# A change to a kernel

A Trainium2 kernel in Tile. Each change is traced through the code before it is run; then its result is given, and at the end why.

## The inputs

From the reference program:

~~~python
D_MODEL = 1024
BATCH = 1
SEQ = 1024
DEPTH = 1
N_HEADS = 16
N_KV_GROUPS = 2
HEADS_PER_GROUP = N_HEADS // N_KV_GROUPS
HEAD_DIM = 64
NSA_WIDTH = N_HEADS * HEAD_DIM
KV_WIDTH = N_KV_GROUPS * HEAD_DIM
CMP_BLOCK = 32
CMP_STRIDE = 16
CMP_HIDDEN = 256
SEL_BLOCK = 64
N_SELECT = 8
WINDOW = 512
Q_BLOCK = 128
CONV_WIDTH = D_MODEL
CONV_KERNEL = 31
REL_BUCKETS = 32
REL_MAX_DIST = 128
EPS = 1e-6
MASK_VALUE = -1e30
FORCE_SCORE = 1e6
IN_WIDTH = NSA_WIDTH + 6 * KV_WIDTH + 3 * N_HEADS + NSA_WIDTH + 3 * CONV_WIDTH + 2 * D_MODEL
kernel_name = "hybrid_conformer_conv_nsa_gated_block"
_first_inputs = setup_inputs
_narrow_inputs = setup_inputs
~~~

The reference program's inputs, by name, type and shape:

~~~text
x: float32 [1, 1024, 1024]
norm_in_g: float32 [1, 1024]
w_in: float32 [1, 1024, 7984]
pos_ck: float32 [1, 32, 64]
w_ck1: float32 [1, 2048, 256]
w_ck2: float32 [1, 256, 64]
pos_cv: float32 [1, 32, 64]
w_cv1: float32 [1, 2048, 256]
w_cv2: float32 [1, 256, 64]
rel_bias: float32 [32, 16]
conv_w: float32 [1, 31, 1024]
conv_b: float32 [1, 1024]
conv_ln_g: float32 [1, 1024]
conv_ln_b: float32 [1, 1024]
w_conv_proj: float32 [1, 1024, 1024]
w_nsa_proj: float32 [1, 1024, 1024]
w_out: float32 [1, 1024, 1024]
norm_f_g: float32 [1024]
~~~

## The kernel

This version passes the check below. Parts that the changes do not touch are left out, as marked.

~~~python
from contextlib import ExitStack
import concourse.bass as bass
import concourse.tile as tile
from concourse import mybir
from concourse.masks import make_identity
from concourse._compat import with_exitstack
F32 = mybir.dt.float32
F32R = mybir.dt.float32r
AF = mybir.ActivationFunctionType
ALU = mybir.AluOpType
AX = mybir.AxisListType
PSUM = bass.MemoryType.PSUM
DRAM = bass.MemoryType.DRAM
P = 128
S = 1024
D = 1024
KT = D // P
NB = S // P
HALF = 512
NH = 16
HG = 8
DK = 64
NC = 63
TAPS = 31
EPS = 1e-6
BIG = 1e30
FORCE = 1e6
GONE = -3e6
TINY = 2.0 ** -126
C_Q = 0
C_KC = 1024
C_VC = 1152
C_KS = 1280
C_VS = 1408
C_KW = 1536
C_VW = 1664
C_ZN = 1840
C_GA = 2864
C_GB = 3888
C_ZC = 4912
C_MG = 5936
K_EDGE = 0
K_ROW = 384
K_KEEP = 385
K_ADD = 449
K_COLS = 513
LOW = -1000000
@with_exitstack
def hybrid_block(ctx, tc, x, norm_in_g, w_in, pos_ck, w_ck1, w_ck2, pos_cv, w_cv1, w_cv2,
# ... lines 50 to 52 left out
    x, w_in, out = x[0], w_in[0], out[0]
    def f(ap):
        return ap.bitcast(F32)
    def sub_low(eng, low, full, high):
        eng.tensor_tensor(low, full, f(high), op=ALU.subtract)
    const = ctx.enter_context(tc.tile_pool(name="const", bufs=1))
    big = ctx.enter_context(tc.tile_pool(name="big", bufs=1))
    wp = ctx.enter_context(tc.tile_pool(name="wp", bufs=2))
    dram = ctx.enter_context(tc.tile_pool(name="dram", bufs=1, space=DRAM))
    ident = const.tile([P, P], F32, name="ident")
    make_identity(nc, ident)
    ones = const.tile([P, P], F32, name="ones")
    nc.vector.memset(ones, 1.0)
    cs = const.tile([P, K_COLS], F32, name="cs")
    gates = const.tile([P, NB, 48], F32, name="gates")
    vec = const.tile([P, KT, 40], F32, name="vec")
    V_G, V_CB, V_LG, V_LB, V_CW = 0, 1, 2, 3, 4
    kca = const.tile([P, 2, DK], F32R, name="kca")
    kcb = const.tile([P, 2, DK], F32R, name="kcb")
    vcm = const.tile([P, 2, 2, P], F32R, name="vcm")
    QD = dram.tile([2, D, S], F32, name="QD")
    KD = dram.tile([2, 2, P, S], F32, name="KD")
    VD = dram.tile([2, 2, S, 192], F32, name="VD")
    ZD = dram.tile([D, S], F32, name="ZD")
    YD = dram.tile([2, D, S], F32, name="YD")
    GD = dram.tile([2 * D, S], F32, name="GD")
    OD = dram.tile([2, D, S], F32, name="OD")
    MD = dram.tile([D, S], F32, name="MD")
    TD = dram.tile([NH, P, 384], F32, name="TD")
    KP = 4
    def load_w(src):
        raw = wp.tile([P, KP, P], F32, tag="raw", name="raw", bufs=3)
        nc.sync.dma_start(raw, src.rearrange("(k p) n -> p k n", p=P))
        return raw
    def split_w(src, kq):
        raw = load_w(src[kq * KP * P:(kq + 1) * KP * P, :])
        wh = wp.tile([P, KP, P], F32R, tag="wh", name="wh", bufs=3)
        wl = wp.tile([P, KP, P], F32R, tag="wl", name="wl", bufs=3)
        nc.scalar.activation(wh, raw, AF.Copy)
        sub_low(nc.gpsimd, wl, raw, wh)
        return wh, wl
    def mm_tile(src, acts, mk):
        pss = [mk(), mk()]
        for kq in range(KT // KP):
            wh, wl = split_w(src, kq)
            for hf in range(2):
                mh, ml = acts[0][hf], acts[1][hf]
                for k in range(KP):
                    kk = kq * KP + k
                    nc.tensor.matmul(pss[hf], wh[:, k, :], mh[:, kk, :], start=(kk == 0), stop=False)
                    nc.tensor.matmul(pss[hf], wh[:, k, :], ml[:, kk, :], start=False, stop=False)
                    nc.tensor.matmul(pss[hf], wl[:, k, :], mh[:, kk, :], start=False, stop=(kk == KT - 1))
        return pss
    def rsqrt_mean(pool, ss, n, w, tag):
        v = pool.tile([P, w], F32, tag=f"{tag}v", name=f"{tag}v")
        s = pool.tile([P, w], F32, tag=f"{tag}s", name=f"{tag}s")
        y = pool.tile([P, w], F32, tag=f"{tag}y", name=f"{tag}y")
        parts = ss if isinstance(ss, list) else [ss]
        pw = w // len(parts)
        for j, part in enumerate(parts):
# ... lines 113 to 120 left out
    def big_pair():
        return [[big.tile([P, KT, HALF], F32R, tag=f"b{part}{hf}", name="act") for hf in range(2)]
                for part in range(2)]
    hT = big_pair()
    with ExitStack() as c1:
        pp = c1.enter_context(tc.tile_pool(name="pp", bufs=8, space=PSUM))
        def bank():
            return pp.tile([P, HALF], F32, tag="mm", name="mm")
        with ExitStack() as c0:
            p0 = c0.enter_context(tc.tile_pool(name="p0", bufs=1))
            xts = []
            for t in range(NB):
                xt = p0.tile([P, D], F32, tag="xt", name="xt", bufs=8)
                (nc.sync if t % 2 == 0 else nc.scalar).dma_start(xt, x[t * P:(t + 1) * P])
                xts.append(xt)
            rows = p0.tile([P, D], F32, name="rows")
# ... lines 137 to 147 left out
            bk = p0.tile([32, 384], F32, name="bk")
            rb = p0.tile([32, NH], F32, name="rb")
# ... lines 150 to 153 left out
            tv = p0.tile([NH, 384], F32, name="tv")
# ... lines 155 to 157 left out
            for hf in range(2):
                ss = p0.tile([P, 4], F32, tag="ss", name="ss", bufs=2)
                for j in range(4):
                    sq = p0.tile([P, D], F32, tag="sq", name="sq", bufs=2)
# ... lines 162 to 173 left out
        pc = c1.enter_context(tc.tile_pool(name="pc", bufs=1, reuse_waits="tile"))
        st = c1.enter_context(tc.tile_pool(name="st", bufs=2, reuse_waits="tile"))
        cv = pc.tile([P, KT, S], F32, name="cv")
        csum = pc.tile([P, S], F32, name="csum")
# ... lines 178 to 197 left out
        def pump(n):
            while n > 0 and taps:
                try:
                    next(taps[0])
                    n -= 1
                except StopIteration:
                    taps.pop(0)
        def project(col, evac, n=6):
            for hf, ps in enumerate(mm_tile(w_in[:, col:col + P], hT, bank)):
                evac(hf, ps)
            pump(n)
        def glu_pair(c0):
            us = []
            for ct in (c0, c0 + 1):
                u = pc.tile([P, TAPS - 1 + S], F32, tag="u", name="u", bufs=3)
                nc.gpsimd.memset(u[:, 0:TAPS - 1], 0.0)
                sg = st.tile([P, S], F32, tag="sg", name="sg", bufs=2)
                def ev_b(hf, ps):
                    nc.scalar.activation(sg[:, hf * HALF:(hf + 1) * HALF], ps, AF.Sigmoid)
                def ev_a(hf, ps):
                    o = TAPS - 1 + hf * HALF
                    nc.vector.tensor_tensor(u[:, o:o + HALF], ps, sg[:, hf * HALF:(hf + 1) * HALF], op=ALU.mult)
# ... lines 220 to 224 left out
        with ExitStack() as c2:
            cp = c2.enter_context(tc.tile_pool(name="cp", bufs=1, reuse_waits="tile"))
            w2s = []
            hidT = []
            for br, (col, pos, w1, w2) in enumerate(((C_KC, pos_ck, w_ck1, w_ck2), (C_VC, pos_cv, w_cv1, w_cv2))):
                w2t = cp.tile([P, 2, DK], F32, tag="w2t", name="w2t", bufs=2)
                nc.sync.dma_start(w2t, w2[0].rearrange("(l p) n -> p l n", p=P))
                prow = cp.tile([P, P], F32, tag="prow", name="prow", bufs=2)
# ... lines 233 to 236 left out
                posT = cp.tile([P, 16], F32, tag="posT", name="posT", bufs=2)
                nc.vector.tensor_copy(posT, pt[:, 0:16])
                xg = [cp.tile([P, 512], F32, tag=f"xg{g}", name="xg") for g in range(2)]
                def ev_x(hf, ps, xg=xg):
                    for g in range(2):
                        for s in range(2):
                            src = ps[g * DK:(g + 1) * DK, :].rearrange("p (m s) -> p m s", s=2)[:, :, s]
                            nc.scalar.activation(xg[g][s * DK:(s + 1) * DK, hf * 256:(hf + 1) * 256], src, AF.Copy)
                project(col, ev_x)
                xp = cp.tile([P, 16, P], F32, tag="xp", name="xp")
# ... lines 247 to 255 left out
                for q in range(4):
                    w1t = cp.tile([P, 4, 256], F32, tag="w1t", name="w1t", bufs=2)
# ... lines 258 to 261 left out
                sgh = cp.tile([P, 256], F32, tag="sgh", name="sgh", bufs=2)
# ... lines 263 to 267 left out
                if br == 0:
                    w2d = cp.tile([P, 2, P], F32, name="w2d")
                    for e in range(2):
                        nc.vector.tensor_copy(w2d[:, :, e * DK:(e + 1) * DK], w2t)
                    ht = cp.tile([P, 2, P], F32, name="ht")
# ... lines 273 to 284 left out
                else:
                    nc.vector.memset(f(vcm), 0.0)
                    for g in range(2):
                        hv = cp.tile([P, 2, P], F32, tag="hv", name="hv", bufs=2)
                        nc.gpsimd.memset(hv, 0.0)
                        for e in range(2):
                            nc.vector.tensor_copy(
                                hv[:, :, e * DK:e * DK + NC],
                                tp[:, 0:256].rearrange("p (j c) -> p j c", j=2)[:, :, g * NC:(g + 1) * NC])
                        vp = bank()
                        for j in range(2):
                            nc.tensor.matmul(vp[:, 0:DK], hv[:, j, :], w2t[:, j, :], start=(j == 0), stop=(j == 1))
                        for e in range(2):
                            r = slice(e * DK, (e + 1) * DK)
                            h0 = e * DK
                            l0 = DK - h0
                            nc.scalar.activation(vcm[r, g, e, h0:h0 + DK], vp[r, 0:DK], AF.Copy)
                            sub_low(nc.vector, vcm[r, g, e, l0:l0 + DK], vp[r, 0:DK], vcm[r, g, e, h0:h0 + DK])
        def ev_k(br):
            def ev(hf, ps):
                kh = st.tile([P, HALF], F32R, tag="eh", name="eh", bufs=2)
                kl = st.tile([P, HALF], F32R, tag="el", name="el", bufs=2)
                nc.scalar.activation(kh, ps, AF.Copy)
                sub_low(nc.vector, kl, ps, kh)
                sl = slice(hf * HALF, (hf + 1) * HALF)
                nc.sync.dma_start(KD[br, 0, :, sl], f(kh))
                nc.sync.dma_start(KD[br, 1, :, sl], f(kl))
            return ev
# ... lines 313 to 315 left out
        with ExitStack() as c2:
            cp = c2.enter_context(tc.tile_pool(name="cpv", bufs=1, reuse_waits="tile"))
            NV = 304
            raw = cp.tile([P, KT, NV], F32, name="rawv")
            wvh = cp.tile([P, KT, NV], F32R, name="wvh")
            wvl = cp.tile([P, KT, NV], F32R, name="wvl")
# ... lines 322 to 325 left out
            for t in range(NB):
                ps = bank()
                tk = slice(t * P, (t + 1) * P)
                tq = slice(t % 4 * P, (t % 4 + 1) * P)
                for k in range(KT):
                    hh, hl = (hT[part][t // 4][:, k, tq] for part in range(2))
                    nc.tensor.matmul(ps[:, 0:NV], hh, wvh[:, k, :], start=(k == 0), stop=False)
                    nc.tensor.matmul(ps[:, 0:NV], hh, wvl[:, k, :], start=False, stop=False)
                    nc.tensor.matmul(ps[:, 0:NV], hl, wvh[:, k, :], start=False, stop=(k == KT - 1))
                nc.scalar.activation(gates[:, t, :], ps[:, 256:NV], AF.Sigmoid)
                vt = st.tile([P, 4, 192], F32R, tag="vt", name="vt", bufs=2)
                pv = ps[:, 0:256].rearrange("p (a d) -> p a d", a=4)
                nc.scalar.activation(vt[:, :, 0:DK], pv, AF.Copy)
                nc.scalar.activation(vt[:, :, 2 * DK:3 * DK], pv, AF.Copy)
                sub_low(nc.vector, vt[:, :, DK:2 * DK], pv, vt[:, :, 0:DK])
                for br in range(2):
                    for g in range(2):
                        nc.sync.dma_start(VD[g, br, tk, :], f(vt[:, 2 * br + g, :]))
                pump(2)
        glu_pair(4)
        for t in range(KT):
            if t == 4:
                glu_pair(6)
            def ev_q(hf, ps):
                qh = st.tile([P, HALF], F32R, tag="eh", name="eh", bufs=2)
                ql = st.tile([P, HALF], F32R, tag="el", name="el", bufs=2)
                nc.scalar.activation(qh, ps, AF.Copy, scale=-DK ** -0.5)
                nc.vector.scalar_tensor_tensor(ql, ps, -DK ** -0.5, f(qh), op0=ALU.mult, op1=ALU.subtract)
                sl = slice(hf * HALF, (hf + 1) * HALF)
                nc.sync.dma_start(QD[0, t * P:(t + 1) * P, sl], f(qh))
                nc.sync.dma_start(QD[1, t * P:(t + 1) * P, sl], f(ql))
            project(C_Q + t * P, ev_q)
        for t in range(KT):
            def ev_zn(hf, ps):
                zs = st.tile([P, HALF], F32, tag="zs", name="zs", bufs=2)
                nc.scalar.activation(zs, ps, AF.Sigmoid)
                nc.vector.tensor_tensor(zs, ps, zs, op=ALU.mult)
                nc.sync.dma_start(ZD[t * P:(t + 1) * P, hf * HALF:(hf + 1) * HALF], zs)
            project(C_ZN + t * P, ev_zn, 8)
        pump(10 ** 6)
        lnp = c1.enter_context(tc.tile_pool(name="lnp", bufs=1, reuse_waits="tile"))
        mu = lnp.tile([P, S], F32, name="mu")
        for hf in range(2):
# ... lines 369 to 372 left out
        vsum = lnp.tile([P, S], F32, name="vsum")
        for k in range(KT):
            nc.vector.tensor_tensor(cv[:, k, :], cv[:, k, :], mu, op=ALU.subtract)
            sq = lnp.tile([P, S], F32, tag="sq", name="sq", bufs=2) if k else vsum
# ... lines 377 to 380 left out
        for hf in range(2):
            nc.tensor.matmul(pvs[hf], ones, vsum[:, hf * HALF:(hf + 1) * HALF], start=True, stop=True)
        rs = rsqrt_mean(lnp, pvs, D, S, "l")
        for k in range(KT):
            sg = st.tile([P, S], F32, tag="sg", name="sg", bufs=2)
# ... lines 386 to 391 left out
        for t in range(KT):
            def ev_zc(hf, ps):
                sl = slice(hf * HALF, (hf + 1) * HALF)
                zs = st.tile([P, HALF], F32, tag="zs", name="zs", bufs=2)
                nc.scalar.activation(zs, ps, AF.Sigmoid)
                nc.vector.tensor_tensor(zs, ps, zs, op=ALU.mult)
                nc.vector.tensor_tensor(zs, zs, cv[:, t, sl], op=ALU.mult)
                yh = st.tile([P, HALF], F32R, tag="eh", name="eh", bufs=2)
                yl = st.tile([P, HALF], F32R, tag="el", name="el", bufs=2)
                nc.scalar.activation(yh, zs, AF.Copy)
                sub_low(nc.vector, yl, zs, yh)
                nc.sync.dma_start(YD[0, t * P:(t + 1) * P, sl], f(yh))
                nc.sync.dma_start(YD[1, t * P:(t + 1) * P, sl], f(yl))
            project(C_ZC + t * P, ev_zc)
    pf = ctx.enter_context(tc.tile_pool(name="pf", bufs=2, space=PSUM))
    def fbank():
        return pf.tile([P, HALF], F32, tag="f", name="fb")
    with ExitStack() as c3:
        psS = c3.enter_context(tc.tile_pool(name="psS", bufs=3, space=PSUM))
        psT = c3.enter_context(tc.tile_pool(name="psT", bufs=2, space=PSUM))
        psO = c3.enter_context(tc.tile_pool(name="psO", bufs=1, space=PSUM))
        gp = c3.enter_context(tc.tile_pool(name="gp", bufs=1, reuse_waits="tile"))
        ap = c3.enter_context(tc.tile_pool(name="ap", bufs=2, reuse_waits="tile"))
        sp = c3.enter_context(tc.tile_pool(name="sp", bufs=2, reuse_waits="tile"))
        def merge_gates():
            for j in range(2 * KT):
                for hf, ps in enumerate(mm_tile(w_in[:, C_MG + j * P:C_MG + (j + 1) * P], hT, fbank)):
                    sl = slice(hf * HALF, (hf + 1) * HALF)
                    mg = ap.tile([P, HALF], F32, tag="mg", name="mg", bufs=1)
                    nc.scalar.activation(mg, ps, AF.Copy)
                    nc.sync.dma_start(GD[j * P:(j + 1) * P, sl], mg)
                yield
        filler = merge_gates()
        def fill(n):
            with tc.high_priority(offset=LOW):
                for _ in range(n):
                    next(filler, None)
        for g in range(2):
            K = {}
            V = {}
            for br in range(2):
                ka = gp.tile([P, S], F32R, tag=f"ka{br}", name="ka")
                kb = gp.tile([P, S], F32R, tag=f"kb{br}", name="kb")
                for part in range(2):
                    src = KD[br, part, g * DK:(g + 1) * DK, :]
                    nc.sync.dma_start(f(ka[part * DK:(part + 1) * DK, :]), src)
                    nc.sync.dma_start(f(kb[(1 - part) * DK:(2 - part) * DK, :]), src)
                vt = gp.tile([P, NB, 192], F32R, tag=f"v{br}", name="v")
                nc.sync.dma_start(f(vt), VD[g, br].rearrange("(c p) n -> p c n", p=P))
                K[br] = (ka, kb)
                V[br] = vt
            bt = gp.tile([P, HG, 256], F32, tag="bt", name="bt")
            for h8 in range(HG):
                row = TD[g * HG + h8].rearrange("p n -> (p n)")
                nc.sync.dma_start(bt[:, h8, :], row[127:127 + P * 383].rearrange("(p n) -> p n", n=383)[:, 0:256])
            bc = gp.tile([P, HG, 72], F32, tag="bc", name="bc")
            nc.gpsimd.memset(bc[:, :, 0:56], 0.0)
            nc.gpsimd.tensor_copy(bc[:, :, 56:72], bt.rearrange("p h (e s) -> p h e s", s=16)[:, :, :, 15])
            def select(qp):
                q = sp.tile([P, HG, 256], F32R, tag="q", name="q", bufs=2)
                for part in range(2):
                    nc.sync.dma_start(
                        f(q[part * DK:(part + 1) * DK]),
                        QD[part, g * 512:(g + 1) * 512, qp * 256:(qp + 1) * 256].rearrange("(h d) n -> d h n", h=HG))
                pcs, masks = [], []
                for b in range(2):
                    i = 2 * qp + b
                    cn = 8 * i + 7
                    sc = psS.tile([P, HALF], F32, tag="s", name="sb").rearrange("p (h c) -> p h c", h=HG)
                    for h8 in range(HG):
                        lhs = q[:, h8, b * P:(b + 1) * P]
                        nc.tensor.matmul(sc[:, h8, :], lhs, kca[:, g, :], start=True, stop=False)
                        nc.tensor.matmul(sc[:, h8, :], lhs, kcb[:, g, :], start=False, stop=True)
                    lt = sp.tile([P, HG, DK], F32, tag="lt", name="lt", bufs=2)
                    pcm = sp.tile([P, HG, DK], F32, tag="pcm", name="pcm", bufs=2)
                    nc.gpsimd.memset(pcm, 0.0)
                    L = lt[:, :, 0:cn]
                    nc.vector.tensor_tensor(L, sc[:, :, 0:cn], bc[:, :, 65 - 8 * i:72], op=ALU.add)
                    mn = sp.tile([P, HG], F32, tag="mn", name="mn")
                    nc.vector.tensor_reduce(mn, L, axis=AX.X, op=ALU.min)
                    nc.vector.tensor_tensor(L, L, mn.unsqueeze(2).broadcast_to([P, HG, cn]), op=ALU.subtract)
                    nc.scalar.activation(L, L, AF.Exp, scale=-1.0)
                    sm = sp.tile([P, HG], F32, tag="sm", name="sm")
                    nc.vector.tensor_reduce(sm, L, axis=AX.X, op=ALU.add)
                    nc.vector.tensor_scalar(sm, sm, 1e-30, None, op0=ALU.max)
                    rc = sp.tile([P, HG], F32, tag="rc", name="rc")
# ... lines 478 to 480 left out
                    if i < 4:
                        rg = sp.tile([P, HG], F32, tag="rg", name="rg")
                        if i == 0:
                            nc.vector.scalar_tensor_tensor(rg, rc, cs[:, K_ROW:K_ROW + 1], gc,
                                                           op0=ALU.mult, op1=ALU.mult)
                        else:
                            nc.vector.tensor_tensor(rg, rc, gc, op=ALU.mult)
                        nc.vector.tensor_tensor(pcm[:, :, 0:cn], L, rg.unsqueeze(2).broadcast_to([P, HG, cn]), op=ALU.mult)
                    else:
                        nc.vector.tensor_tensor(L, L, rc.unsqueeze(2).broadcast_to([P, HG, cn]), op=ALU.mult)
                        nc.vector.scalar_tensor_tensor(L, L, TINY, L, op0=ALU.is_ge, op1=ALU.mult)
                        nc.gpsimd.tensor_tensor(pcm[:, :, 0:cn], L, gc.unsqueeze(2).broadcast_to([P, HG, cn]), op=ALU.mult)
                        ih = sp.tile([P, 68], F32, tag="ih", name="ih")
                        nc.gpsimd.memset(ih, 0.0)
                        nc.vector.tensor_reduce(ih[:, 1:1 + cn], L.rearrange("p h c -> p c h"), axis=AX.X, op=ALU.add)
                        im = sp.tile([P, 16], F32, tag="im", name="im")
                        nc.vector.tensor_reduce(im, ih[:, 1:65].rearrange("p (j w) -> p j w", w=4), axis=AX.X, op=ALU.add)
# ... lines 498 to 501 left out
                        m8 = sp.tile([P, 8], F32, tag="m8", name="m8")
                        nc.vector.max(m8, im)
                        rp = sp.tile([P, 16], F32, tag="rp", name="rp")
                        nc.vector.match_replace(rp, m8, im, GONE)
                        msk = sp.tile([P, 16], F32, tag="msk", name="msk", bufs=4)
                        nc.vector.tensor_scalar(msk, rp, 0.5 * (GONE - FORCE), BIG, op0=ALU.is_gt, op1=ALU.mult)
                    pcs.append(pcm)
                    masks.append(msk)
                pch, pcl = [], []
                for hp2 in range(2):
                    tp = psT.tile([P, HALF], F32, tag="t", name="tb")
                    for hq in range(2):
                        hp = 2 * hp2 + hq
                        for b in range(2):
                            nc.tensor.transpose(tp[:, (2 * hq + b) * P:(2 * hq + b + 1) * P],
                                                pcs[b][:, 2 * hp:2 * hp + 2, :].rearrange("p h c -> p (h c)"), ident)
                    th = sp.tile([P, HALF], F32R, tag="pch", name="pch", bufs=3)
                    tl = sp.tile([P, HALF], F32R, tag="pcl", name="pcl", bufs=3)
# ... lines 520 to 524 left out
            def scores(q, h8, b, qp, br, msk):
# ... lines 526 to 532 left out
                elif n == 640:
                    cuts = [384, 256]
                else:
                    cuts = [HALF, n - HALF]
                pt = ap.tile([P, S if br == 0 else 640], F32, tag=f"p{br}", name="p", bufs=3)
                ac = ap.tile([P, 4], F32, tag="ac", name="ac", bufs=8)
                lhs = q[:, h8, b * P:(b + 1) * P]
                pieces = []
                o = 0
                for w in cuts:
                    s = psS.tile([P, HALF], F32, tag="s", name="sb")
                    ks = slice(first * P + o, first * P + o + w)
                    nc.tensor.matmul(s[:, 0:w], lhs, ka[:, ks], start=True, stop=False)
                    nc.tensor.matmul(s[:, 0:w], lhs, kb[:, ks], start=False, stop=True)
                    fw = min(max(far - o, 0), w)
                    if fw:
# ... lines 549 to 555 left out
                    if fw < w:
                        if br == 0 and i >= 4:
                            cm = ap.tile([P, P], F32, tag="cm", name="cm", bufs=3)
# ... lines 559 to 576 left out
            def softmax(parts, h8, qp, br):
                sm = ap.tile([P, 2], F32, tag="smx", name="smx", bufs=4)
                rc = ap.tile([P, 2], F32, tag="rcx", name="rcx", bufs=4)
                for b, (pt, n, mn) in enumerate(parts):
                    nc.scalar.activation(pt[:, 0:n], pt[:, 0:n], AF.Exp, bias=mn, scale=-1.0, accum_out=sm[:, b:b + 1])
                nc.vector.tensor_scalar(sm, sm, 1e-30, None, op0=ALU.max)
                nc.vector.reciprocal(rc, sm)
                gcol = (1 + br) * NH + g * HG + h8
                for b, (pt, n, mn) in enumerate(parts):
                    nc.gpsimd.tensor_scalar(pt[:, 0:n], pt[:, 0:n], rc[:, b:b + 1],
                                            gates[:, 2 * qp + b, gcol:gcol + 1], op0=ALU.mult, op1=ALU.mult)
            def weigh(O, parts, e, qp, br, last):
                lo = [0 if br == 0 else max(0, 2 * qp + b - 4) for b in range(2)]
                units = []
                for c in range(lo[0], 2 * qp + 2):
                    bs = [b for b in range(2) if lo[b] <= c <= 2 * qp + b]
                    units.append((c, bs))
                units.sort(key=lambda u: len(u[1]))
                banks, cur, used = [], [], 0
                for u in units:
                    if used + len(u[1]) > 4:
                        banks.append(cur)
                        cur, used = [], 0
                    cur.append((u, used))
                    used += len(u[1])
                banks.append(cur)
                for bi, bk in enumerate(banks):
                    tp = psT.tile([P, HALF], F32, tag="t", name="tb")
                    w = 0
                    for (c, bs), o in bk:
                        for j, b in enumerate(bs):
                            k0 = (c - lo[b]) * P
                            nc.tensor.transpose(tp[:, (o + j) * P:(o + j + 1) * P], parts[b][0][:, k0:k0 + P], ident)
                        w = (o + len(bs)) * P
                    th = ap.tile([P, HALF], F32R, tag="th", name="th", bufs=2)
                    tl = ap.tile([P, HALF], F32R, tag="tl", name="tl", bufs=2)
                    nc.scalar.activation(th[:, 0:w], tp[:, 0:w], AF.Copy)
                    sub_low(nc.vector, tl[:, 0:w], tp[:, 0:w], th[:, 0:w])
                    for ui, ((c, bs), o) in enumerate(bk):
                        lhs = V[br][:, c, e * DK:e * DK + P]
                        dst = O[:, e * 256 + bs[0] * P:e * 256 + (bs[-1] + 1) * P]
                        sl = slice(o * P, (o + len(bs)) * P)
                        end = last and bi == len(banks) - 1 and ui == len(bk) - 1
                        nc.tensor.matmul(dst, lhs, th[:, sl], start=False, stop=False)
                        nc.tensor.matmul(dst, lhs, tl[:, sl], start=False, stop=end)
            def attend(qp, sel):
                q, masks, pch, pcl = sel
                for hp in range(HG // 2):
                    fr = slice(g * 512 + hp * P, g * 512 + (hp + 1) * P)
                    tk = slice(qp * 256, (qp + 1) * 256)
                    zt = ap.tile([P, 256], F32, tag="zt", name="zt", bufs=2)
                    nc.sync.dma_start(zt, ZD[fr, tk])
                    O = psO.tile([P, HALF], F32, tag="o", name="ob")
                    for e in range(2):
                        h8 = 2 * hp + e
                        parts = {}
                        for br in (1, 0):
                            parts[br] = [scores(q, h8, b, qp, br, masks[b]) for b in range(2)]
                            softmax(parts[br], h8, qp, br)
                        sl = slice((hp % 2) * 256, (hp % 2 + 1) * 256)
                        dst = O[:, e * 256:(e + 1) * 256]
                        nc.tensor.matmul(dst, vcm[:, g, e, :], pch[hp // 2][:, sl], start=True, stop=False)
                        nc.tensor.matmul(dst, vcm[:, g, e, :], pcl[hp // 2][:, sl], start=False, stop=False)
                        weigh(O, parts[1], e, qp, 1, False)
                        weigh(O, parts[0], e, qp, 0, True)
                    ot = ap.tile([P, 256], F32, tag="ot", name="ot", bufs=2)
                    lo, hi = slice(0, DK), slice(DK, P)
                    nc.scalar.activation(ot[lo], O[hi, 0:256], AF.Copy)
                    nc.scalar.activation(ot[hi], O[lo, 256:512], AF.Copy)
                    nc.vector.tensor_tensor(ot[lo], O[lo, 0:256], ot[lo], op=ALU.add)
                    nc.vector.tensor_tensor(ot[hi], O[hi, 256:512], ot[hi], op=ALU.add)
                    nc.gpsimd.tensor_tensor(ot, ot, zt, op=ALU.mult)
                    oh = ap.tile([P, 256], F32R, tag="oh", name="oh", bufs=2)
                    ol = ap.tile([P, 256], F32R, tag="ol", name="ol", bufs=2)
                    nc.scalar.activation(oh, ot, AF.Copy)
                    sub_low(nc.gpsimd, ol, ot, oh)
                    nc.sync.dma_start(OD[0, fr, tk], f(oh))
                    nc.sync.dma_start(OD[1, fr, tk], f(ol))
                    if hp % 2:
                        fill(1)
            order = [0, 1, 2, 3]
            sels = {order[0]: select(order[0])}
            for n, qp in enumerate(order):
                if n + 1 < len(order):
                    sels[order[n + 1]] = select(order[n + 1])
                attend(qp, sels.pop(qp))
        fill(10 ** 3)
    ctx.enter_context(tc.high_priority(offset=2 * LOW))
    def load_big(src):
        acts = big_pair()
        for part in range(2):
            for hf in range(2):
                for q in range(2):
                    nc.sync.dma_start(
                        f(acts[part][hf][:, 4 * q:4 * q + 4, :]),
                        src[part, q * HALF:(q + 1) * HALF, hf * HALF:(hf + 1) * HALF].rearrange("(k p) n -> p k n", p=P))
        return acts
    ep = ctx.enter_context(tc.tile_pool(name="ep", bufs=2, reuse_waits="tile"))
    pe = ctx.enter_context(tc.tile_pool(name="pe", bufs=6, space=PSUM, reuse_waits="tile"))
    def ebank():
        return pe.tile([P, HALF], F32, tag="e", name="eb")
    ya = load_big(YD)
    for t in range(KT):
        for hf, ps in enumerate(mm_tile(w_conv_proj[0][:, t * P:(t + 1) * P], ya, ebank)):
            sl = slice(hf * HALF, (hf + 1) * HALF)
            gt = ep.tile([P, HALF], F32, tag="gt", name="gt", bufs=2)
            nc.sync.dma_start(gt, GD[t * P:(t + 1) * P, sl])
            nc.scalar.activation(gt, gt, AF.Sigmoid)
            mt = ep.tile([P, HALF], F32, tag="mt", name="mt", bufs=2)
            nc.vector.tensor_tensor(mt, ps, gt, op=ALU.mult)
            nc.sync.dma_start(MD[t * P:(t + 1) * P, sl], mt)
    oa = load_big(OD)
    mgh = ep.tile([P, KT, S], F32R, name="mgh", bufs=1)
    mgl = ep.tile([P, KT, S], F32R, name="mgl", bufs=1)
    for t in range(KT):
        for hf, ps in enumerate(mm_tile(w_nsa_proj[0][:, t * P:(t + 1) * P], oa, ebank)):
            sl = slice(hf * HALF, (hf + 1) * HALF)
            gt = ep.tile([P, HALF], F32, tag="gt", name="gt", bufs=2)
            nc.sync.dma_start(gt, GD[D + t * P:D + (t + 1) * P, sl])
            nc.scalar.activation(gt, gt, AF.Sigmoid)
            mt = ep.tile([P, HALF], F32, tag="mt", name="mt", bufs=2)
            nc.sync.dma_start(mt, MD[t * P:(t + 1) * P, sl])
            nc.vector.tensor_tensor(gt, ps, gt, op=ALU.mult)
            nc.vector.tensor_tensor(gt, gt, mt, op=ALU.add)
            nc.scalar.activation(mgh[:, t, sl], gt, AF.Copy)
            sub_low(nc.vector, mgl[:, t, sl], gt, mgh[:, t, sl])
    gf = ep.tile([P, D], F32, name="gf", bufs=1)
    nc.sync.dma_start(gf, norm_f_g.unsqueeze(0).broadcast_to([P, D]))
    x0 = big.tile([P, NB, HALF], F32, tag="b01", name="x0")
    ss = ep.tile([P, NB, 2], F32, name="ss", bufs=1)
    for dh in range(2):
        tg = ep if dh == 0 else big
        woh = tg.tile([P, KT, HALF], F32R, tag="woh" if dh == 0 else "b00", name="woh", bufs=1)
        wol = tg.tile([P, KT, HALF], F32R, tag="wol" if dh == 0 else "b10", name="wol", bufs=1)
# ... lines 711 to 718 left out
        for t in range(NB):
            tk = slice(t * P, (t + 1) * P)
            ds_ = slice(dh * HALF, (dh + 1) * HALF)
            xt = ep.tile([P, HALF], F32, tag="gt", name="xr", bufs=2)
            nc.sync.dma_start(xt, x[tk, ds_])
            ps = ebank()
            for k in range(KT):
                nc.tensor.matmul(ps, mgh[:, k, tk], woh[:, k, :], start=(k == 0), stop=False)
                nc.tensor.matmul(ps, mgh[:, k, tk], wol[:, k, :], start=False, stop=False)
                nc.tensor.matmul(ps, mgl[:, k, tk], woh[:, k, :], start=False, stop=(k == KT - 1))
            sq = ep.tile([P, HALF], F32, tag="mt", name="sq", bufs=2)
            dst = x0[:, t, :] if dh == 0 else xt
            nc.vector.tensor_tensor(dst, ps, xt, op=ALU.add)
            nc.scalar.activation(sq, dst, AF.Square, accum_out=ss[:, t, dh:dh + 1])
            if dh:
                s1 = ep.tile([P, 1], F32, tag="s1", name="s1")
                nc.vector.tensor_tensor(s1, ss[:, t, 0:1], ss[:, t, 1:2], op=ALU.add)
                r = rsqrt_mean(ep, s1, D, 1, "f")
                ot = ep.tile([P, D], F32, tag="ot", name="ot", bufs=2)
# ... lines 738 to 763 left out
_INS = ["x", "norm_in_g", "w_in", "pos_ck", "w_ck1", "w_ck2", "pos_cv", "w_cv1", "w_cv2", "rel_bias", "conv_w",
        "conv_b", "conv_ln_g", "conv_ln_b", "w_conv_proj", "w_nsa_proj", "w_out", "norm_f_g"]
def kernel(**inputs):
# ... lines 767 to 775 left out
    for name, a in given.items():
        arrays[f"in_{name}_dram"] = a
        args.append(nc.dram_tensor(f"in_{name}_dram", a.shape, _mybir.dt.from_np(a.dtype), kind="ExternalInput").ap())
    args.append(nc.dram_tensor("out_0_dram", (1, S, D), F32, kind="ExternalOutput").ap())
# ... lines 780 to 784 left out
~~~

## The check

Each version is built for the chip and then run in the instruction-level simulator with its race detector on. The run must end, and the outputs must be finite and agree with the reference within bounds. A version can fail by a data race, a semaphore race, a deadlock, NaN or inf, wrong values, a read of memory that it has not written, or a refusal by the build. The simulator fills memory that was never written with NaN and refuses most reads of bytes that still belong to an earlier tile. Tile gives a tile its slot at its first write; tiles of one tag take their slots in the order in which the code first writes them, while other ready work may be reordered; a deadlock over slots is found when the kernel is built.

## Change 1, to the kernel above

~~~diff
--- before.py
+++ after.py
@@ -81,7 +81,7 @@
     TD = dram.tile([NH, P, 384], F32, name="TD")
     KP = 4
     def load_w(src):
-        raw = wp.tile([P, KP, P], F32, tag="raw", name="raw", bufs=3)
+        raw = wp.tile([P, KP, P], F32, tag="raw", name="raw", bufs=2)
         nc.sync.dma_start(raw, src.rearrange("(k p) n -> p k n", p=P))
         return raw
     def split_w(src, kq):
@@ -91,6 +91,17 @@
         nc.scalar.activation(wh, raw, AF.Copy)
         sub_low(nc.gpsimd, wl, raw, wh)
         return wh, wl
+    def mm_seq(src, acts, mk):
+        ws = [split_w(src, kq) for kq in range(KT // KP)]
+        for hf in range(2):
+            ps = mk()
+            mh, ml = acts[0][hf], acts[1][hf]
+            for kk in range(KT):
+                (wh, wl), k = ws[kk // KP], kk % KP
+                nc.tensor.matmul(ps, wh[:, k, :], mh[:, kk, :], start=(kk == 0), stop=False)
+                nc.tensor.matmul(ps, wh[:, k, :], ml[:, kk, :], start=False, stop=False)
+                nc.tensor.matmul(ps, wl[:, k, :], mh[:, kk, :], start=False, stop=(kk == KT - 1))
+            yield hf, ps
     def mm_tile(src, acts, mk):
         pss = [mk(), mk()]
         for kq in range(KT // KP):
@@ -403,21 +414,22 @@
                 nc.sync.dma_start(YD[0, t * P:(t + 1) * P, sl], f(yh))
                 nc.sync.dma_start(YD[1, t * P:(t + 1) * P, sl], f(yl))
             project(C_ZC + t * P, ev_zc)
-    pf = ctx.enter_context(tc.tile_pool(name="pf", bufs=2, space=PSUM))
+    pf = ctx.enter_context(tc.tile_pool(name="pf", bufs=1, space=PSUM))
+    ev = ctx.enter_context(tc.tile_pool(name="ev", bufs=2, reuse_waits="tile"))
     def fbank():
         return pf.tile([P, HALF], F32, tag="f", name="fb")
     with ExitStack() as c3:
         psS = c3.enter_context(tc.tile_pool(name="psS", bufs=3, space=PSUM))
-        psT = c3.enter_context(tc.tile_pool(name="psT", bufs=2, space=PSUM))
+        psT = c3.enter_context(tc.tile_pool(name="psT", bufs=3, space=PSUM))
         psO = c3.enter_context(tc.tile_pool(name="psO", bufs=1, space=PSUM))
         gp = c3.enter_context(tc.tile_pool(name="gp", bufs=1, reuse_waits="tile"))
         ap = c3.enter_context(tc.tile_pool(name="ap", bufs=2, reuse_waits="tile"))
         sp = c3.enter_context(tc.tile_pool(name="sp", bufs=2, reuse_waits="tile"))
         def merge_gates():
             for j in range(2 * KT):
-                for hf, ps in enumerate(mm_tile(w_in[:, C_MG + j * P:C_MG + (j + 1) * P], hT, fbank)):
+                for hf, ps in mm_seq(w_in[:, C_MG + j * P:C_MG + (j + 1) * P], hT, fbank):
                     sl = slice(hf * HALF, (hf + 1) * HALF)
-                    mg = ap.tile([P, HALF], F32, tag="mg", name="mg", bufs=1)
+                    mg = ev.tile([P, HALF], F32, tag="mg", name="mg", bufs=1)
                     nc.scalar.activation(mg, ps, AF.Copy)
                     nc.sync.dma_start(GD[j * P:(j + 1) * P, sl], mg)
                 yield
@@ -426,6 +438,7 @@
             with tc.high_priority(offset=LOW):
                 for _ in range(n):
                     next(filler, None)
+        fill(2 * KT)
         for g in range(2):
             K = {}
             V = {}
@@ -448,23 +461,26 @@
             nc.gpsimd.memset(bc[:, :, 0:56], 0.0)
             nc.gpsimd.tensor_copy(bc[:, :, 56:72], bt.rearrange("p h (e s) -> p h e s", s=16)[:, :, :, 15])
             def select(qp):
-                q = sp.tile([P, HG, 256], F32R, tag="q", name="q", bufs=2)
-                for part in range(2):
-                    nc.sync.dma_start(
-                        f(q[part * DK:(part + 1) * DK]),
-                        QD[part, g * 512:(g + 1) * 512, qp * 256:(qp + 1) * 256].rearrange("(h d) n -> d h n", h=HG))
+                q = []
+                for hp in range(HG // 2):
+                    qt = sp.tile([P, 2, 256], F32R, tag="q", name="q", bufs=6)
+                    for part in range(2):
+                        r0 = g * 512 + hp * P
+                        nc.sync.dma_start(
+                            f(qt[part * DK:(part + 1) * DK]),
+                            QD[part, r0:r0 + P, qp * 256:(qp + 1) * 256].rearrange("(h d) n -> d h n", h=2))
+                    q += [qt[:, 0, :], qt[:, 1, :]]
                 pcs, masks = [], []
                 for b in range(2):
                     i = 2 * qp + b
                     cn = 8 * i + 7
                     sc = psS.tile([P, HALF], F32, tag="s", name="sb").rearrange("p (h c) -> p h c", h=HG)
                     for h8 in range(HG):
-                        lhs = q[:, h8, b * P:(b + 1) * P]
+                        lhs = q[h8][:, b * P:(b + 1) * P]
                         nc.tensor.matmul(sc[:, h8, :], lhs, kca[:, g, :], start=True, stop=False)
                         nc.tensor.matmul(sc[:, h8, :], lhs, kcb[:, g, :], start=False, stop=True)
                     lt = sp.tile([P, HG, DK], F32, tag="lt", name="lt", bufs=2)
-                    pcm = sp.tile([P, HG, DK], F32, tag="pcm", name="pcm", bufs=2)
-                    nc.gpsimd.memset(pcm, 0.0)
+                    nc.gpsimd.memset(lt[:, :, cn:DK], 0.0)
                     L = lt[:, :, 0:cn]
                     nc.vector.tensor_tensor(L, sc[:, :, 0:cn], bc[:, :, 65 - 8 * i:72], op=ALU.add)
                     mn = sp.tile([P, HG], F32, tag="mn", name="mn")
@@ -485,14 +501,14 @@
                                                            op0=ALU.mult, op1=ALU.mult)
                         else:
                             nc.vector.tensor_tensor(rg, rc, gc, op=ALU.mult)
-                        nc.vector.tensor_tensor(pcm[:, :, 0:cn], L, rg.unsqueeze(2).broadcast_to([P, HG, cn]), op=ALU.mult)
+                        nc.vector.tensor_tensor(L, L, rg.unsqueeze(2).broadcast_to([P, HG, cn]), op=ALU.mult)
                     else:
                         nc.vector.tensor_tensor(L, L, rc.unsqueeze(2).broadcast_to([P, HG, cn]), op=ALU.mult)
                         nc.vector.scalar_tensor_tensor(L, L, TINY, L, op0=ALU.is_ge, op1=ALU.mult)
-                        nc.gpsimd.tensor_tensor(pcm[:, :, 0:cn], L, gc.unsqueeze(2).broadcast_to([P, HG, cn]), op=ALU.mult)
                         ih = sp.tile([P, 68], F32, tag="ih", name="ih")
                         nc.gpsimd.memset(ih, 0.0)
                         nc.vector.tensor_reduce(ih[:, 1:1 + cn], L.rearrange("p h c -> p c h"), axis=AX.X, op=ALU.add)
+                        nc.gpsimd.tensor_tensor(L, L, gc.unsqueeze(2).broadcast_to([P, HG, cn]), op=ALU.mult)
                         im = sp.tile([P, 16], F32, tag="im", name="im")
                         nc.vector.tensor_reduce(im, ih[:, 1:65].rearrange("p (j w) -> p j w", w=4), axis=AX.X, op=ALU.add)
                         nc.vector.tensor_tensor(im, im, ih[:, 0:64].rearrange("p (j w) -> p j w", w=4)[:, :, 0], op=ALU.add)
@@ -505,7 +521,7 @@
                         nc.vector.match_replace(rp, m8, im, GONE)
                         msk = sp.tile([P, 16], F32, tag="msk", name="msk", bufs=4)
                         nc.vector.tensor_scalar(msk, rp, 0.5 * (GONE - FORCE), BIG, op0=ALU.is_gt, op1=ALU.mult)
-                    pcs.append(pcm)
+                    pcs.append(lt)
                     masks.append(msk)
                 pch, pcl = [], []
                 for hp2 in range(2):
@@ -534,9 +550,9 @@
                     cuts = [384, 256]
                 else:
                     cuts = [HALF, n - HALF]
-                pt = ap.tile([P, S if br == 0 else 640], F32, tag=f"p{br}", name="p", bufs=3)
+                pt = ap.tile([P, S if br == 0 else 640], F32, tag=f"p{br}", name="p", bufs=4)
                 ac = ap.tile([P, 4], F32, tag="ac", name="ac", bufs=8)
-                lhs = q[:, h8, b * P:(b + 1) * P]
+                lhs = q[h8][:, b * P:(b + 1) * P]
                 pieces = []
                 o = 0
                 for w in cuts:
@@ -608,8 +624,8 @@
                             k0 = (c - lo[b]) * P
                             nc.tensor.transpose(tp[:, (o + j) * P:(o + j + 1) * P], parts[b][0][:, k0:k0 + P], ident)
                         w = (o + len(bs)) * P
-                    th = ap.tile([P, HALF], F32R, tag="th", name="th", bufs=2)
-                    tl = ap.tile([P, HALF], F32R, tag="tl", name="tl", bufs=2)
+                    th = ap.tile([P, HALF], F32R, tag="th", name="th", bufs=3)
+                    tl = ap.tile([P, HALF], F32R, tag="tl", name="tl", bufs=3)
                     nc.scalar.activation(th[:, 0:w], tp[:, 0:w], AF.Copy)
                     sub_low(nc.vector, tl[:, 0:w], tp[:, 0:w], th[:, 0:w])
                     for ui, ((c, bs), o) in enumerate(bk):
@@ -639,28 +655,25 @@
                         nc.tensor.matmul(dst, vcm[:, g, e, :], pcl[hp // 2][:, sl], start=False, stop=False)
                         weigh(O, parts[1], e, qp, 1, False)
                         weigh(O, parts[0], e, qp, 0, True)
-                    ot = ap.tile([P, 256], F32, tag="ot", name="ot", bufs=2)
+                    ot = ap.tile([P, 256], F32, tag="ot", name="ot", bufs=1)
                     lo, hi = slice(0, DK), slice(DK, P)
                     nc.scalar.activation(ot[lo], O[hi, 0:256], AF.Copy)
                     nc.scalar.activation(ot[hi], O[lo, 256:512], AF.Copy)
                     nc.vector.tensor_tensor(ot[lo], O[lo, 0:256], ot[lo], op=ALU.add)
                     nc.vector.tensor_tensor(ot[hi], O[hi, 256:512], ot[hi], op=ALU.add)
                     nc.gpsimd.tensor_tensor(ot, ot, zt, op=ALU.mult)
-                    oh = ap.tile([P, 256], F32R, tag="oh", name="oh", bufs=2)
-                    ol = ap.tile([P, 256], F32R, tag="ol", name="ol", bufs=2)
+                    oh = ap.tile([P, 256], F32R, tag="oh", name="oh", bufs=1)
+                    ol = ap.tile([P, 256], F32R, tag="ol", name="ol", bufs=1)
                     nc.scalar.activation(oh, ot, AF.Copy)
                     sub_low(nc.gpsimd, ol, ot, oh)
                     nc.sync.dma_start(OD[0, fr, tk], f(oh))
                     nc.sync.dma_start(OD[1, fr, tk], f(ol))
-                    if hp % 2:
-                        fill(1)
             order = [0, 1, 2, 3]
             sels = {order[0]: select(order[0])}
             for n, qp in enumerate(order):
                 if n + 1 < len(order):
                     sels[order[n + 1]] = select(order[n + 1])
                 attend(qp, sels.pop(qp))
-        fill(10 ** 3)
     ctx.enter_context(tc.high_priority(offset=2 * LOW))
     def load_big(src):
         acts = big_pair()
@@ -671,20 +684,19 @@
                         f(acts[part][hf][:, 4 * q:4 * q + 4, :]),
                         src[part, q * HALF:(q + 1) * HALF, hf * HALF:(hf + 1) * HALF].rearrange("(k p) n -> p k n", p=P))
         return acts
+    ya = load_big(YD)
+    for t in range(KT):
+        for hf, ps in mm_seq(w_conv_proj[0][:, t * P:(t + 1) * P], ya, fbank):
+            sl = slice(hf * HALF, (hf + 1) * HALF)
+            gt = ev.tile([P, HALF], F32, tag="ev", name="gt")
+            nc.sync.dma_start(gt, GD[t * P:(t + 1) * P, sl])
+            nc.scalar.activation(gt, gt, AF.Sigmoid)
+            nc.vector.tensor_tensor(gt, ps, gt, op=ALU.mult)
+            nc.sync.dma_start(MD[t * P:(t + 1) * P, sl], gt)
     ep = ctx.enter_context(tc.tile_pool(name="ep", bufs=2, reuse_waits="tile"))
-    pe = ctx.enter_context(tc.tile_pool(name="pe", bufs=6, space=PSUM, reuse_waits="tile"))
+    pe = ctx.enter_context(tc.tile_pool(name="pe", bufs=7, space=PSUM, reuse_waits="tile"))
     def ebank():
         return pe.tile([P, HALF], F32, tag="e", name="eb")
-    ya = load_big(YD)
-    for t in range(KT):
-        for hf, ps in enumerate(mm_tile(w_conv_proj[0][:, t * P:(t + 1) * P], ya, ebank)):
-            sl = slice(hf * HALF, (hf + 1) * HALF)
-            gt = ep.tile([P, HALF], F32, tag="gt", name="gt", bufs=2)
-            nc.sync.dma_start(gt, GD[t * P:(t + 1) * P, sl])
-            nc.scalar.activation(gt, gt, AF.Sigmoid)
-            mt = ep.tile([P, HALF], F32, tag="mt", name="mt", bufs=2)
-            nc.vector.tensor_tensor(mt, ps, gt, op=ALU.mult)
-            nc.sync.dma_start(MD[t * P:(t + 1) * P, sl], mt)
     oa = load_big(OD)
     mgh = ep.tile([P, KT, S], F32R, name="mgh", bufs=1)
     mgl = ep.tile([P, KT, S], F32R, name="mgl", bufs=1)
@@ -694,7 +706,7 @@
             gt = ep.tile([P, HALF], F32, tag="gt", name="gt", bufs=2)
             nc.sync.dma_start(gt, GD[D + t * P:D + (t + 1) * P, sl])
             nc.scalar.activation(gt, gt, AF.Sigmoid)
-            mt = ep.tile([P, HALF], F32, tag="mt", name="mt", bufs=2)
+            mt = ev.tile([P, HALF], F32, tag="ev", name="mt")
             nc.sync.dma_start(mt, MD[t * P:(t + 1) * P, sl])
             nc.vector.tensor_tensor(gt, ps, gt, op=ALU.mult)
             nc.vector.tensor_tensor(gt, gt, mt, op=ALU.add)
@@ -726,7 +738,7 @@
                 nc.tensor.matmul(ps, mgh[:, k, tk], woh[:, k, :], start=(k == 0), stop=False)
                 nc.tensor.matmul(ps, mgh[:, k, tk], wol[:, k, :], start=False, stop=False)
                 nc.tensor.matmul(ps, mgl[:, k, tk], woh[:, k, :], start=False, stop=(k == KT - 1))
-            sq = ep.tile([P, HALF], F32, tag="mt", name="sq", bufs=2)
+            sq = ev.tile([P, HALF], F32, tag="ev", name="sq")
             dst = x0[:, t, :] if dh == 0 else xt
             nc.vector.tensor_tensor(dst, ps, xt, op=ALU.add)
             nc.scalar.activation(sq, dst, AF.Square, accum_out=ss[:, t, dh:dh + 1])
~~~

### Trace

1. Hunks in order.
- `raw` drops from 3 to 2 buffers.
- `mm_seq` is new: two `split_w` pairs, then one PSUM bank per half, yielded to the caller.
- `pf` goes 2→1 and `psT` 2→3. New pool `ev` takes over tag `mg`.
- `merge_gates` uses `mm_seq`. `fill(2 * KT)` moves ahead of the group loop, and the later fills are gone.
- In `select`, one `q` tile of 8 heads (2 buffers) becomes four `qt` tiles of 2 heads, tag `q`, `bufs=6`. `pcm` disappears and `lt` is gated in place.
- `pt` goes 3→4 and `th`/`tl` 2→3. `ot`, `oh`, `ol` go 2→1.
- The conv projection moves before `ep` and uses `mm_seq`, `fbank` and tag `ev`. `pe` goes 6→7. Tag `mt` becomes `ev` in the tail.

2. PSUM banks. During attention: pf 1 + psS 3 + psT 3 + psO 1 = 8. In the tail: pf 1 + pe 7 = 8. The Trainium skill's PSUM page gives 8 banks of 2 KiB, and each of these tiles is 512 fp32, so both sums fit exactly.

3. SBUF during attention, in bytes per partition.
- const 8992 (`cs` rounded to 2080), big 65536, wp 4096+6144+6144 = 16384, ev 2048+4096 = 6144.
- gp 16384+12288+8192+2304 = 39168.
- ap: p0 16384, p1 10240, ac 256, cm 1536, smx and rcx 256, th and tl 12288, zt 2048, ot/oh/ol 3072, giving 46080.
- sp: q 12288, lt 4096, small tiles 1408, pch and pcl 12288, giving 30080.

The total is 212384. The skill's SBUF page gives 224 KiB less a 16 KiB carveout, which is about 208 KiB, so about 400 bytes remain. `scores` and `select` have left-out lines that may hold small tiles, so this closes only for the printed tiles. In the tail, wp −2048, ev +6144 and `mt` −4096 cancel.

4. `mm_seq`. Does it lock on 3 `wh` slots and one bank? Call n holds wh slots 0 and 1, and call n+1 takes slot 2 and then waits for slot 0. Slot 0 is freed by the half-1 matmuls of call n. Those need the bank freed by `nc.scalar.activation(mg, ps, AF.Copy)` of half 0, whose `mg` slot is freed by a DMA. Everything waited for is written earlier in the code and depends on nothing later. The generator body runs inside `next`, so the evacuation of half 0 is written before the second `mk()`. With `raw` at 2, each raw tile is freed by its own `wh` and `wl` instructions.

5. `fill(2 * KT)` makes 16 `next` calls for 16 values of j, so every GD row is written. GD is read later by the conv projection, and Tile tracks that dependency. `load_big(YD)` reuses tags b00 to b11 and waits for hT's last reader, a merge-gate matmul. That matmul needs only wp, pf and ev, none of which attention uses. No cycle arises there.

6. In-place `lt`. Is column 63 written? `nc.gpsimd.memset(lt[:, :, cn:DK], 0.0)` covers cn = 8i+7 to 63; at i = 7 that is one column, at i = 0 it is 57. Does gating spoil the importance sum? `tensor_reduce(ih[:, 1:1 + cn], ...)` is written before the GpSimd multiply by `gc`, so the write-after-read is tracked and the sum sees ungated values. The data agree with the old `pcm`.

7. New `qt` operands. Row range r0 to r0+128 holds heads 2hp and 2hp+1; the rearrange puts d on partitions, and `part` selects partitions 0–63 or 64–127. `q[h8]` is [128, 256] and `q[h8][:, b * P:(b + 1) * P]` is [128, 128]. Heads match the old indexing.

8. Slots of tag `q`. Each `select` writes four tiles. The main loop writes `select(0)`, then at n = 0 `select(1)`, and only then `attend(0)`. Name the tiles Q0–Q3 (select 0) and Q4–Q7 (select 1). With six slots, Q0–Q5 get slots at once. Q6 needs Q0's release, Q7 needs Q1's. Q0 is last read by the scores of heads 0 and 1 in `attend(0)`, and Q1 by those of heads 2 and 3. The old tag had two whole 8-head slots, so `select(1)` waited for nothing in `attend(0)`'s reads of q. The question is whether `attend(0)` can reach the scores of heads 2 and 3 while `select(1)` is unfinished.

9. What `select(1)` holds. Its sc(b=0) and sc(b=1) take two of three psS slots, tag `s`, and by tag order both are first written before any `s` tile of `attend(0)`. Each can start with Q4 and Q5 (heads 0–3). Neither can finish before heads 6 and 7, which need Q7. `nc.vector.tensor_tensor(L, sc[:, :, 0:cn], ...)` reads all 8 heads at once, so `lt`, the softmax and the transposes of `pcs` all wait for Q7. One psS slot is left for `attend(0)`.

10. `attend(0)`, hp = 0. Head 0 writes two p1 tiles (br 1, b = 0, 1) and two p0 tiles; head 1 does likewise. That is 4 of 4 slots in each of p1 and p0. The score matmuls of heads 0 and 1 pass one at a time through the third psS slot, so Q0 is released and Q6 loads. That much works without any `weigh`.

11. Head 2. Its br 1, b = 0 matmul can fill the single free `s` bank, but evacuation into `pt` needs a fifth p1 slot. That slot comes only when head 0's first p1 tile is released. Its last reader is `nc.tensor.transpose(tp[...], parts[b][0][:, k0:k0 + P], ident)` in `weigh`. That `tp` is tag `t`, and `select(1)` writes its own two `t` tiles earlier in the code, so the `weigh` tile cannot be first written before them. With three psT banks, space is not the obstacle; the order is.

12. The ring. `select(1)`'s `t` tiles need `pcs`, hence both sc complete, hence Q7. Q7 needs Q1 released, hence eight score evaluations for heads 2 and 3 (2 heads × 2 branches × 2 b). With one `s` bank, only the first can be issued before its `pt` slot is needed. That slot needs `weigh` for head 0, which needs a `t` tile behind `select(1)`'s. The ring is closed.

Could the left-out lines of `scores` open it? They evacuate `s`, but `softmax` and `weigh` read `pt`, so each score must land in a `pt` tile. Could reordering open it? Each link is a data dependency, a tag order or a slot release, not a scheduling choice.

13. For contrast, `pch` with `bufs=3` also makes `select(1)` wait on `attend(0)`: its fourth `pch` tile waits for the first. There, both `t` tiles of `select(1)` are already first written before the stall, and `weigh` goes on in the remaining banks. That wait resolves; the `q` wait lies before the `t` tiles and does not.

14. Weighing. The data path, banks and DRAM ordering hold. SBUF is tight but fits on the printed tiles. The slot ring over `q`, `p1`, `s` and `t` at the first pair (g = 0, select 1 against attend 0) follows on every schedule, so the forecast is a deadlock found while the kernel is built.

Verdict before the run: it deadlocks (chance of passing: 7 in 100).

### Result

The version deadlocked.

~~~text
DeadlockException: Deadlock detected!
Tile ih_7139 (needed by I-7140, InstMemset from kernel.py::509) is waiting for a slot of tag 'ih' (without tag= or offset=, a tile's tag is its name) of pool 'sp' (bufs=2); all of that tag's slots are held by ih_6189, ih_6235.
Tile bc_9707 (needed by I-9708, InstMemset from kernel.py::461) is waiting for a slot of tag 'bc' (without tag= or offset=, a tile's tag is its name) of pool 'gp' (bufs=1); all of that tag's slots are held by bc_5367.
Tile zt_5852 (needed by I-5853, InstDMACopy from kernel.py::644) is waiting for a slot of tag 'zt' (without tag= or offset=, a tile's tag is its name) of pool 'ap' (bufs=2); all of that tag's slots are held by zt_5558, zt_5705.
Tile ka_9682 (needed by I-9684, InstDMACopy from kernel.py::450) is waiting for a slot of tag 'ka0' of pool 'gp' (bufs=1); all of that tag's slots are held by ka_5342.
Tile kb_9683 (needed by I-9685, InstDMACopy from kernel.py::451) is waiting for a slot of tag 'kb0' of pool 'gp' (bufs=1); all of that tag's slots are held by kb_5343.
Tile v_9688 (needed by I-9689, InstDMACopy from kernel.py::453) is waiting for a slot of tag 'v0' of pool 'gp' (bufs=1); all of that tag's slots are held by v_5348.
Tile ka_9690 (needed by I-9692, InstDMACopy from kernel.py::450) is waiting for a slot of tag 'ka1' of pool 'gp' (bufs=1); all of that tag's slots are held by ka_5350.
Tile kb_9691 (needed by I-9693, InstDMACopy from kernel.py::451) is waiting for a slot of tag 'kb1' of pool 'gp' (bufs=1); all of that tag's slots are held by kb_5351.
Tile v_9696 (needed by I-9697, InstDMACopy from kernel.py::453) is waiting for a slot of tag 'v1' of pool 'gp' (bufs=1); all of that tag's slots are held by v_5356.
Tile bt_9698 (needed by I-9699, InstDMACopy from kernel.py::459) is waiting for a slot of tag 'bt' (without tag= or offset=, a tile's tag is its name) of pool 'gp' (bufs=1); all of that tag's slots are held by bt_5358.
[cut]
~~~

## Trying a fix

Step 12 already found this ring. `zt_5852` waits in `ap` behind `zt_5558` and `zt_5705`, so `attend(0)` has not finished its first head pair. The cut message omits `q`, whose `bufs=6` must become 8; one fewer `p0` slot pays for it.

~~~diff
--- before.py
+++ after.py
@@ -464,5 +464,5 @@
                 q = []
                 for hp in range(HG // 2):
-                    qt = sp.tile([P, 2, 256], F32R, tag="q", name="q", bufs=6)
+                    qt = sp.tile([P, 2, 256], F32R, tag="q", name="q", bufs=8)
                     for part in range(2):
                         r0 = g * 512 + hp * P
@@ -551,5 +551,5 @@
                 else:
                     cuts = [HALF, n - HALF]
-                pt = ap.tile([P, S if br == 0 else 640], F32, tag=f"p{br}", name="p", bufs=4)
+                pt = ap.tile([P, S if br == 0 else 640], F32, tag=f"p{br}", name="p", bufs=3 if br == 0 else 4)
                 ac = ap.tile([P, 4], F32, tag="ac", name="ac", bufs=8)
                 lhs = q[h8][:, b * P:(b + 1) * P]
~~~

With eight slots, `select(1)` loads all its heads before `attend(0)` releases any, and `select(2)` waits only on `attend(0)`. Two more `q` tiles add 4096 bytes per partition and one fewer `p0` tile returns 4096, so the printed total stays 212384. Three `p0` slots are what the passing kernel had. The risks are the unseen small tiles against about 400 spare bytes, and a later fault in the reordered tail that the deadlock hid. Chance of passing: 83 in 100.

The patched version passed the check.

The run confirms that eight `q` slots with three `p0` slots build and pass in the simulator; the patched version was not run on a chip. The patch cures the fault and gives up the fourth `p0` slot.

"`select(2)` waits only on `attend(0)`" holds for `q` alone: under `pch` with `bufs=3` its second tile waits for `select(1)`'s first, last read in `attend(1)`. The reordered tail passed too. That `bufs=6` "must become 8" is more than the run shows. Seven slots were not run.

## Why change 1 failed

The deciding rule is stated under "The check": tiles of one tag are first written in code order. The `t` tiles of `select(1)` are written from `pcs`, which needs the eighth `q` tile, and by that rule the `weigh` tiles of `attend(0)` come after those. The eighth `q` tile waits for Q1, whose last readers need a `p1` slot that only `weigh` releases.

Before the change, two `q` tiles of all eight heads protected these lines: both selects could load without any release from `attend(0)`.

On a chip. The build stops while the instructions are being ordered, so no program exists and nothing reaches a chip.

The trace in hindsight. Steps 8 to 12 decided it, and they hold. The space sum of step 3 recounts to 212384, leaving about 400 bytes. The patched version keeps that sum, +4096 for `q` and −4096 for `p0`, and it passed, so the unseen small tiles fit as well.

Step 13, the `pch` wait with `bufs=3`, is supported too: the first kernel, which passed, has the same `bufs=3` and the same order of `select` and `attend`.

Step 12 rested partly on left-out lines of `scores`, inferring from `softmax` and `weigh` that each score lands in `pt`. The printed part of the message names neither `q`, `p1`, `s` nor `t`, so the ring itself is shown by the code and by the repair, not by the printed waits.

To carry over. When a per-call tile is split into smaller tiles with fewer slots in total, count how many a call needs beyond the free slots, and find the last reader behind each release that they wait for. Then check whether any of those readers needs, directly or through the slots of other tags, a tile of a tag whose earlier tiles wait on the missing slots. Here the first release came freely and the second did not.
